# A change to a kernel

A Trainium2 kernel in Tile. Each change is traced through the code before it is run; then its result is given, and at the end why.

## The inputs

From the reference program:

~~~python
D_MODEL = 1024
BATCH = 1
SEQ = 256
DEPTH = 1
PLE_DIM = 256
EPS = 1e-6
SSD_HEADS = 16
SSD_HEAD_DIM = 64
SSD_INNER = SSD_HEADS * SSD_HEAD_DIM
SSD_GROUPS = 2
SSD_STATE = 64
SSD_CONV = 4
SSD_CHUNK = 128
SSD_CONV_CH = SSD_INNER + 2 * SSD_GROUPS * SSD_STATE
ATT_HEADS = 16
ATT_HEAD_DIM = 64
ATT_INNER = ATT_HEADS * ATT_HEAD_DIM
MOBA_BLOCK = 256
MOBA_TOPK = 3
MOBA_QCHUNK = 16
ROPE_THETA = 10000.0
IN_SPLITS = (SSD_INNER, SSD_CONV_CH, SSD_HEADS, ATT_INNER, ATT_INNER, ATT_INNER, D_MODEL, D_MODEL)
IN_WIDTH = 7440
N_GROUPS = 4
EXPERTS_PER_GROUP = 8
TOPK_IN_GROUP = 2
D_EXPERT = 256
kernel_name = "hybrid_ssd_moba_hiermoe_block"
~~~

The reference program's inputs, by name, type and shape:

~~~text
x: float32 [1, 256, 1024]
p: float32 [1, 1, 256, 256]
positions: int32 [1, 256]
attn_norm_w: float32 [1, 1024]
w_in: float32 [1, 1024, 7440]
conv_w: float32 [1, 4, 1280]
conv_b: float32 [1, 1280]
dt_bias: float32 [1, 16]
a_log: float32 [1, 16]
d_skip: float32 [1, 16]
ssd_norm_w: float32 [1, 1024]
w_ssd_out: float32 [1, 1024, 1024]
w_attn_out: float32 [1, 1024, 1024]
w_out: float32 [1, 1024, 1024]
moe_norm_w: float32 [1, 1024]
w_router_group: float32 [1, 1024, 4]
b_router_group: float32 [1, 4]
w_router_expert: float32 [1, 1024, 32]
b_router_expert: float32 [1, 32]
w_exp_gate: float32 [1, 4, 8, 1024, 256]
w_exp_up: float32 [1, 4, 8, 1024, 256]
w_exp_down: float32 [1, 4, 8, 256, 1024]
ple_norm_w: float32 [1, 1024]
w_ple: float32 [1, 256, 1024]
w_ple_gate: float32 [1, 1024, 1024]
final_norm_w: float32 [1024]
~~~

## The kernel

This version passes the check below. Parts that the changes do not touch are left out, as marked.

~~~python
from collections import deque
import numpy as np
import concourse.bass as bass
import concourse.tile as tile
from concourse import mybir
from concourse.bass import ds
F32 = mybir.dt.float32
F32R = mybir.dt.float32r
BF16 = mybir.dt.bfloat16
I32 = mybir.dt.int32
U32 = mybir.dt.uint32
AF = mybir.ActivationFunctionType
OP = mybir.AluOpType
AX = mybir.AxisListType
ET = mybir.EngineType
PSUM = bass.MemoryType.PSUM
DRAM = bass.MemoryType.DRAM
P = 128
D = 1024
S = 256
NT = S // P
NK = D // P
NE = 32
CAP = 32
PREFETCH = {117: 2, 133: 4, 149: 2, 153: 2, 161: 2, 165: 2}
SPLIT_AHEAD = 2
SPLIT_UNTIL = 28
LOAD_AHEAD = 4
LOAD_UNTIL = 24
NPRE = 16
FIRST = 1
NF1 = (3, 0)
NT1 = (5, 0)
SPLIT_FIRST = 60
PLE_AT = 84
NRING = 19
NROUND = S // CAP
MAXOV = 16
EPS = 1e-6
NPAGE = 23
NQUART = 6
BIG = -1.0e30
MAGIC = 12582912.0
IN_CHUNKS = (
    [("t0", 2304, 464), ("bc", 2048, 256), ("x0", 1024, 512), ("x1", 1536, 512)]
    + [(f"t{i}", 2304 + 464 + 448 * (i - 1), 448) for i in range(1, 6)]
    + [("t6", 5008, 384)]
    + [("z0", 0, 512), ("z1", 512, 512)]
    + [("gs0", 5392, 512), ("gs1", 5904, 512), ("ga0", 6416, 512), ("ga1", 6928, 512)]
)
CST = {}
_o = 0
for _n, _w in (("ident", 128), ("tris", 128), ("ones", 128), ("slot1", 32), ("io32", 32), ("gid", 32), ("io16", 16),
               ("eid", 1), ("r32", 8)):
    CST[_n] = (_o, _w)
    _o += _w
CSTW = _o
CSA = {}
_o = 0
# ... lines 60 to 62 left out
CSAW = _o
PAR = {}
# ... lines 65 to 69 left out
PARW = _o
# ... lines 71 to 83 left out
def split_row_blocks(w, cols):
    out = []
    for c0, cw in cols:
        for h in range(2):
            out.append(w[h * 512:(h + 1) * 512, c0:c0 + cw].reshape(4, P, cw).transpose(1, 0, 2).reshape(-1))
    return np.concatenate(out)
def feature_cols(v):
    return v.reshape(-1, P).T
def lay_out(a):
# ... lines 93 to 96 left out
    def put(n, v):
        m, d = (CST, c) if n in CST else (CSA, ca)
        d[:, m[n][0]:m[n][0] + m[n][1]] = v
    put("ident", np.eye(P))
    put("triu", i[:, None] <= i[None, :])
    put("tris", i[:, None] < i[None, :])
# ... lines 103 to 109 left out
    put("eid", i[:, None])
    put("r32", CAP * np.arange(1, 9))
    f = lambda n: np.asarray(a[n])[0]
    par = np.concatenate([
# ... lines 114 to 124 left out
    return {
# ... lines 126 to 132 left out
        "anw": f("attn_norm_w")[None],
        "fnw": np.asarray(a["final_norm_w"])[None],
        "wr": wr.reshape(P, NK, 36),
        "w_in": split_row_blocks(f("w_in"), [(c0, cw) for _, c0, cw in IN_CHUNKS]),
# ... lines 137 to 145 left out
def build(tc, nc, A, out):
    from contextlib import ExitStack
    with ExitStack() as ctx:
        ctx.enter_context(tc.manual_schedule(engines={ET.SP}))
        emit(ctx, tc, nc, A, out)
def emit(ctx, tc, nc, A, out):
    V, SC, PE, G, SP = nc.vector, nc.scalar, nc.tensor, nc.gpsimd, nc.sync
    kp = ctx.enter_context(tc.tile_pool(name="keep", bufs=1))
    sm = ctx.enter_context(tc.tile_pool(name="small", bufs=2))
    pgp = ctx.enter_context(tc.tile_pool(name="pages", bufs=NPAGE))
    qp = ctx.enter_context(tc.tile_pool(name="quarter", bufs=NQUART))
    psp = ctx.enter_context(tc.tile_pool(name="psum", bufs=1, space=PSUM))
    drp = ctx.enter_context(tc.tile_pool(name="dram", bufs=1, space=DRAM))
    def pg(shape, name, dt=F32):
        return pgp.tile([P] + shape, dt, tag="pg", name=name)
    def qt(shape, name, dt=F32):
        return qp.tile([P] + shape, dt, tag="qt", name=name)
    def acc(name, n=2):
        return [psp.tile([P, 512], F32, tag="acc", name=f"{name}_{i}", bufs=4) for i in range(n)]
    def ps1(shape, name, parts=P, dt=F32):
        return psp.tile([parts] + shape, dt, tag="s", name=name, bufs=2)
    def ps2(shape, name, parts=P, dt=F32):
        return psp.tile([parts] + shape, dt, tag="pt", name=name, bufs=1)
    def ps3(shape, name, parts=P):
        return psp.tile([parts] + shape, F32, tag="o", name=name, bufs=1)
    mm = lambda o, l, r, start, stop: PE.matmul(o, l, r, start=start, stop=stop, skip_group_check=True)
    def mmh(o, l, r, start, stop):
        with tc.high_priority(offset=FIRST):
            mm(o, l, r, start, stop)
    def late(f):
        return lambda *a, **k: tc.keep_in_program_order(f(*a, **k))
    cst = kp.tile([P, CSTW], F32, name="cst")
    par = kp.tile([P, PARW], F32, name="par")
    C = lambda n: cst[:, CST[n][0]:CST[n][0] + CST[n][1]]
    R = lambda n: par[:, PAR[n][0]:PAR[n][0] + PAR[n][1]]
    x_sb = pg([NT, D], "x_sb")
    early = pg([2048], "early")
    E_ = lambda n: early[:, CSA[n][0]:CSA[n][0] + CSA[n][1]]
    eo = [CSAW]
    def et(shape, parts=P):
        n = int(np.prod(shape))
        a = early[0:parts, eo[0]:eo[0] + n]
        eo[0] += n
        assert eo[0] <= 2048
        if len(shape) == 1:
            return a
        names = "abcd"[:len(shape)]
        return a.rearrange(f"p ({' '.join(names)}) -> p {' '.join(names)}", **dict(zip(names, shape)))
    xn = pg([NT, D], "xn")
    anb = pg([D], "anb")
    spread = lambda n: bass.AP(tensor=A[n].tensor, offset=A[n].offset, ap=[[0, P], [1, D]])
    SP.dma_start(x_sb[:, 0, :], A["x"][0:P, :])
    SP.dma_start(anb, spread("anw"))
    SP.dma_start(cst, A["cst"])
    SP.dma_start(par, A["par"])
    ident = C("ident")
    blocks = []
    off = 0
    for n, c0, cw in IN_CHUNKS:
        for h in range(2):
            blocks.append((n, h, "w_in", off, cw))
            off += P * 4 * cw
    for src in ("w_so", "w_ao"):
        for c in range(2):
            for h in range(2):
                blocks.append((f"{src}{c}", h, src, (c * 2 + h) * P * 2048, 512))
    for h in range(2):
        for c in range(2):
            blocks.append((f"w_o{c}", h, "w_o", (c * 2 + h) * P * 2048, 512))
    raws, his, los = {}, {}, {}
    def w_load(b):
        n, h, src, off, cw = blocks[b]
        t = pg([4, cw], f"wr{b}")
        raws[b] = t
        tf = t.rearrange("p k c -> p (k c)")
        for o, n in ((0, 2 * cw), (2 * cw, 2 * cw)) if b == 0 else ((0, 4 * cw),):
            SP.dma_start(tf[:, o:o + n], bass.AP(tensor=A[src].tensor, offset=A[src].offset + off + o,
                                                 ap=[[4 * cw, P], [1, n]]))
            if b == 0 and o == 0:
                SP.dma_start(x_sb[:, 1, :], A["x"][P:2 * P, :])
    def split(hi, lo, raw, pieces, scales=None):
        n = raw.shape[1]
        if scales is not None:
            for i in range(n):
                sc = scales[:, i:i + 1]
# ... lines 231 to 238 left out
    def w_split(b):
        cw = blocks[b][4]
        his[b], los[b] = pg([4, cw], f"wh{b}", F32R), pg([4, cw], f"wl{b}", F32R)
        with tc.high_priority(offset=SPLIT_FIRST if b > 2 else 1):
            split(his[b], los[b], raws.pop(b), 4 if b < 2 else 2)
    w_load(0)
    w_load(1)
    pos_i = kp.tile([P, NT], I32, name="pos_i")
    SP.dma_start(pos_i, A["pos"])
    rank_c = kp.tile([P, 2 * P], BF16, name="rank_c")
    SP.dma_start(rank_c, A["rank_c"])
    SP.dma_start(early[:, 0:CSAW], A["csa"])
    mhalf = kp.tile([P, 4], F32, name="mhalf")
    G.memset(mhalf, -0.5)
    def rms_inv(ss, n, scale, eps, name, E=V):
        v = sm.tile([P, n], F32, name="v" + name, tag="rv")
        r = sm.tile([P, n], F32, name="r" + name, tag="rr")
        E.tensor_scalar(v, ss, scale, eps, op0=OP.mult, op1=OP.add)
        G.tensor_tensor(r, v, mhalf[:, 0:n], op=OP.pow)
        return r
# ... lines 259 to 261 left out
    def norm_factor(t):
        ss = sm.tile([P, 1], F32, name=f"ss{t}", tag="ss")
        if t:
            for j in range(2):
                s = slice(512 * j, 512 * j + 512)
                G.tensor_tensor(xn[:, t, s], x_sb[:, t, s], anb[:, s], op=OP.mult)
        SC.activation(sq1 if t else xn[:, t, :], x_sb[:, t, :], AF.Square, accum_out=ss)
        inv1[t] = rms_inv(ss, 1, 1.0 / D, EPS, f"a{t}", G if t else V)
    def norm_transpose(t):
        ts_ = slice(t * P, (t + 1) * P)
        for j in range(2):
            s = slice(512 * j, 512 * j + 512)
            if t:
                SC.activation(xn[:, t, s], xn[:, t, s], AF.Copy, scale=inv1[t])
            else:
                V.scalar_tensor_tensor(xn[:, t, s], x_sb[:, t, s], inv1[t], anb[:, s], op0=OP.mult, op1=OP.mult)
        for j in range(2):
            pt = ps1([4, P], f"hTp{t}{j}")
            for k4 in range(4):
                k = 4 * j + k4
                PE.transpose(pt[:, k4, :], xn[:, t, k * P:(k + 1) * P], ident)
            ks = slice(4 * j, 4 * j + 4)
            SC.copy(hT_hi[:, ks, ts_], pt)
            V.tensor_tensor(hT_lo[:, ks, ts_], pt, hT_hi[:, ks, ts_].bitcast(F32), op=OP.subtract)
    start = tc.manual_schedule(engines={ET.PE, ET.Activation, ET.DVE})
    start.__enter__()
    norm_factor(0)
    norm_transpose(0)
    cwh = et([50])
    CW = lambda tap, f: cwh[:, tap * 10 + f:tap * 10 + f + 1]
    CB = lambda f: cwh[:, 40 + f:41 + f]
    trig = {}
    def emit_trig():
        W = NT * 32
# ... lines 296 to 301 left out
        posf = sm.tile([P, NT], F32, name="posf", tag="posf")
# ... lines 303 to 307 left out
        V.tensor_tensor(a12[:, 1], ang, a1, op=OP.subtract)
        for c, part in enumerate(two_over_pi_parts()):
            V.tensor_scalar(pr[:, c], a12.rearrange("p a w -> p (a w)"), part, None, op0=OP.mult)
        V.tensor_scalar(rd, pr, MAGIC, MAGIC, op0=OP.add, op1=OP.subtract)
        V.tensor_tensor(pr, pr, rd, op=OP.subtract)
        V.tensor_reduce(fr, pr.rearrange("p c (a w) -> p w (c a)", a=2), axis=AX.X, op=OP.add)
        for i, sh in enumerate((0.25, 0.0)):
            V.tensor_scalar(q[:, i], fr, sh, None, op0=OP.add)
        V.tensor_scalar(r2, q, MAGIC, MAGIC, op0=OP.add, op1=OP.subtract)
        V.tensor_tensor(q, q, r2, op=OP.subtract)
        V.tensor_scalar(q, q, 0.4999999, -0.4999999, op0=OP.min, op1=OP.max)
        cs = et([NT, 64])
        sn = et([NT, 64])
        for i, dst in enumerate((cs, sn)):
            SC.activation(dst[:, :, 32:64], q[:, i].rearrange("p (t f) -> p t f", t=NT), AF.Sin, scale=2.0 * np.pi)
        V.tensor_copy(cs[:, :, 0:32], cs[:, :, 32:64])
        V.tensor_scalar(sn[:, :, 0:32], sn[:, :, 32:64], -1.0, None, op0=OP.mult)
        trig["cs"], trig["sn"] = cs, sn
    T = {}
    def fm_chunk(b0, nf, rhs_hi, rhs_lo, name):
        ps = [t.rearrange("p (f s) -> p f s", f=2) for t in acc(name, nf // 2)]
        for h in range(2):
            ensure(b0 + h)
            hi, lo = his[b0 + h], los[b0 + h]
            for k4 in range(4):
                k = 4 * h + k4
                for f in range(nf):
                    fs = slice(f * P, (f + 1) * P)
                    st = k == 0 and f % 2 == 0
                    o = ps[f // 2][:, f % 2, :]
                    mmh(o, hi[:, k4, fs], rhs_hi[:, k, :], st, False)
                    mmh(o, hi[:, k4, fs], rhs_lo[:, k, :], False, False)
                    mmh(o, lo[:, k4, fs], rhs_hi[:, k, :], False, k == NK - 1)
                yield
            his.pop(b0 + h), los.pop(b0 + h)
        T[name] = ps
    def tm_chunk(b0, cw, name):
        ps = acc(name)
        order = [(h, t) for h in range(2) for t in range(NT)]
        for h, t in sorted(order, key=lambda a: a[1]) if b0 == 0 else order:
            ensure(b0 + h, 0 if b0 == 0 and t == 0 else None)
            hi, lo = his[b0 + h], los[b0 + h]
            for k4 in range(4):
                k = 4 * h + k4
                ts_ = slice(t * P, (t + 1) * P)
                o = ps[t][:, 0:cw]
                mmh(o, hT_hi[:, k, ts_], hi[:, k4, :], k == 0, False)
                mmh(o, hT_hi[:, k, ts_], lo[:, k4, :], False, False)
                mmh(o, hT_lo[:, k, ts_], hi[:, k4, :], False, k == NK - 1)
                if k4 % 2:
                    yield
                if b0 == 0 and (k, t) == NF1:
                    norm_factor(1)
                if b0 == 0 and (k, t) == NT1:
                    norm_transpose(1)
            if t == NT - 1:
# ... lines 364 to 366 left out
    def ensure(b, ahead=None):
        if ahead is None:
            ahead = SPLIT_AHEAD if b < SPLIT_UNTIL else 1
        while splitted[0] <= min(b + ahead, len(blocks) - 1):
            while loaded[0] <= min(splitted[0] + (LOAD_AHEAD if b < LOAD_UNTIL else 1), len(blocks) - 1):
                w_load(loaded[0])
                loaded[0] += 1
            w_split(splitted[0])
            splitted[0] += 1
    def conv_silu(ps, raw, u, f0, nf, name):
        for i in range(nf // 2):
            SC.copy(raw[:, 2 * i:2 * i + 2], ps[i])
        for f in range(nf):
            SC.activation(u[:, f, :], ps[f // 2][:, f % 2, :], AF.Identity, scale=CW(3, f0 + f), bias=CB(f0 + f))
        for f in range(nf):
            for d in (1, 2, 3):
                V.scalar_tensor_tensor(u[:, f, d:S], raw[:, f, 0:S - d], CW(3 - d, f0 + f), u[:, f, d:S],
                                       op0=OP.mult, op1=OP.add)
        SC.activation(raw, u, AF.Tanh)
        V.scalar_tensor_tensor(u, raw, 1.0, u, op0=OP.add, op1=OP.mult)
    def ev_bc():
        ssd_s = pg([4, 512], "ssd_s")
        T["ssd_s"] = ssd_s
        raw = ssd_s[:, 0].rearrange("p (f s) -> p f s", f=2)
        T["bc"] = ssd_s[:, 1].rearrange("p (f s) -> p f s", f=2)
        conv_silu(T.pop("ps_bc"), raw, T["bc"], 8, 2, "bc")
    def ev_x(c):
        if c == 0:
            T["xraw"] = pg([NK, S], "xraw")
            T["xs"] = pg([NK, S], "xsT")
        s = slice(4 * c, 4 * c + 4)
        conv_silu(T.pop(f"ps_x{c}"), T["xraw"][:, s], T["xs"][:, s], 4 * c, 4, f"x{c}")
        if c == 1:
            T.pop("xraw")
# ... lines 401 to 418 left out
    def ev_z(c):
        ps = T.pop(f"ps_z{c}")
        if c == 0:
            T["gz"] = pg([NK, S], "gz")
        for i in range(2):
            g = T["gz"][:, 4 * c + 2 * i:4 * c + 2 * i + 2]
            SC.activation(g, ps[i], AF.Tanh, scale=0.5)
            V.scalar_tensor_tensor(g, g, 1.0, ps[i], op0=OP.add, op1=OP.mult)
    def ev_g(n, c):
        ps = T.pop(f"ps_{n}{c}")
        if c == 0:
            T["t" + n] = pg([NK, S], "t" + n)
        for i in range(2):
            SC.activation(T["t" + n][:, 4 * c + 2 * i:4 * c + 2 * i + 2], ps[i], AF.Tanh, scale=0.5)
# ... lines 433 to 438 left out
        SC.activation(u, ab, AF.Exp, scale=-1.0)
        V.tensor_scalar(d, u, 2.0, None, op0=OP.add)
        V.reciprocal(d, d)
        V.tensor_tensor(s, u, d, op=OP.mult)
        V.tensor_tensor(z, s, s, op=OP.mult)
# ... lines 444 to 446 left out
        V.scalar_tensor_tensor(q, q, 2.0, s, op0=OP.add, op1=OP.mult)
# ... lines 448 to 454 left out
    def ssd():
# ... lines 456 to 473 left out
        scr = drp.tile([16, NT, P], F32, name="scr")
        SP.dma_start(scr, acT)
        LT = []
# ... lines 477 to 497 left out
        for c in range(NT):
            for j in range(2):
                px = ps1([4, P], f"xtok{c}{j}")
                for f in range(4):
                    PE.transpose(px[:, f, :], xs[:, 4 * j + f, c * P:(c + 1) * P], ident)
                V.tensor_tensor(Xdt[:, c, 512 * j:512 * j + 512].rearrange("p (h d) -> p h d", d=64),
                                px.rearrange("p f (a d) -> p (f a) d", d=64),
                                dt[:, c, 8 * j:8 * j + 8, None].to_broadcast([P, 8, 64]), op=OP.mult)
                yield
        XC = pg([NT, D], "XC")
# ... lines 508 to 551 left out
    def ssd_norm():
        y, gz = T.pop("xs"), T.pop("gz")
        pss = ps2([2, NT, 64], "ssq")
        for g in range(2):
            s = slice(4 * g, 4 * g + 4)
            V.tensor_tensor(y[:, s], y[:, s], gz[:, s], op=OP.mult)
            SC.activation(gz[:, s], y[:, s], AF.Square)
            sr = qt([S], f"sr{g}")
            V.tensor_reduce(sr, gz[:, s].rearrange("p f t -> p t f"), axis=AX.X, op=OP.add)
            yield
            for t in range(NT):
                mm(pss[:, g, t, :], sr[:, t * P:(t + 1) * P], C("ones")[:, 0:64], True, True)
        sc_ = sm.tile([P, 4], F32, name="ssqc", bufs=1)
        V.tensor_copy(sc_.rearrange("p (g t) -> p g t", g=2), pss[:, :, :, 0])
        inv = rms_inv(sc_, 4, 1.0 / 512, 4 * EPS, "ssd")
        for _ in range(3):
            yield
        pib = ps1([4, P], "invb")
        for j in range(4):
            PE.transpose(pib[:, j, :], inv[:, j:j + 1].to_broadcast([P, P]), ident)
        hi, lo = pg([NK, S], "yn_hi", F32R), pg([NK, S], "yn_lo", F32R)
        for f in range(NK):
# ... lines 574 to 582 left out
    def rope(w):
        src = T.pop(w)
        dst = pg([NK, S], f"rT{w}")
        for t in range(NT):
            xv = src[:, t, :].rearrange("p (h d) -> p h d", d=64)
            tt = pg([2, 16, 64], f"ro{w}{t}")
            t1, t2 = tt[:, 0], tt[:, 1]
# ... lines 590 to 597 left out
            for j in range(2):
                pt = ps2([4, P], f"rt{w}{t}{j}")
                for f in range(4):
                    PE.transpose(pt[:, f, :], t1f[:, (4 * j + f) * P:(4 * j + f + 1) * P], ident)
                SC.copy(dst[:, 4 * j:4 * j + 4, t * P:(t + 1) * P], pt)
                yield
        T[f"r{w}"] = dst
    cm0 = E_("cmask")
    cm1 = early[:, CSA["zero"][0]:CSA["zero"][0] + 256]
    def attention():
        qT, kT, v = T.pop("r0"), T.pop("r1"), T.pop(2)
        OT_hi, OT_lo = pg([NK, S], "OT_hi", F32R), pg([NK, S], "OT_lo", F32R)
        H = 16
        pexp, ptT, po = {}, {}, {}
        def scores(h):
            f, b = h // 2, slice(64 * (h % 2), 64 * (h % 2) + 64)
# ... lines 614 to 616 left out
            m = sm.tile([P, 2], F32, name=f"m{h}", tag="m", bufs=3)
            sm_ = qt([3 * P], f"sm{h}")
            V.tensor_tensor_reduce(out=sm_[:, 0:P], in0=s[:, 0:P], in1=cm0, scale=1.0, scalar=-3.0e38, op0=OP.add, op1=OP.max, accum_out=m[:, 0:1])
            V.tensor_tensor_reduce(out=sm_[:, P:], in0=s[:, P:], in1=cm1, scale=1.0, scalar=-3.0e38, op0=OP.add, op1=OP.max, accum_out=m[:, 1:2])
            nm = sm.tile([P, 2], F32, name=f"nm{h}", tag="nm", bufs=3)
            V.tensor_scalar(nm, m, -0.125, None, op0=OP.mult)
            e = qt([3 * P], f"e{h}")
            su = sm.tile([P, 2], F32, name=f"su{h}", tag="su", bufs=3)
            SC.activation(e[:, 0:P], sm_[:, 0:P], AF.Exp, scale=0.125, bias=nm[:, 0:1], accum_out=su[:, 0:1])
            SC.activation(e[:, P:], sm_[:, P:], AF.Exp, scale=0.125, bias=nm[:, 1:2], accum_out=su[:, 1:2])
            V.reciprocal(su, su)
            V.tensor_scalar(e[:, 0:P], e[:, 0:P], su[:, 0:1], None, op0=OP.mult)
            V.tensor_scalar(e[:, P:], e[:, P:], su[:, 1:2], None, op0=OP.mult)
            pexp[h] = e
        def trans(h):
            e = pexp.pop(h)
            pt = ps2([3, P], f"eT{h}")
            for j in range(3):
                PE.transpose(pt[:, j, :], e[:, j * P:(j + 1) * P], ident)
            t = qt([3, P], f"eTs{h}")
            (SC.copy if h % 2 else V.tensor_copy)(t, pt)
            ptT[h] = t
        def pv(f):
            o = ps3([S], f"o{f}")
            for j in range(2):
                for hh in range(2):
                    h = 2 * f + hh
                    t = ptT[h].rearrange("p a b -> p (a b)")
                    r = (0, S) if j == 0 else (S, 3 * P)
                    mm(o[64 * hh:64 * hh + 64, j * P:S], v[:, j, 64 * h:64 * h + 64], t[:, r[0]:r[1]], j == 0, j == 1)
            for hh in range(2):
                ptT.pop(2 * f + hh)
            SC.copy(OT_hi[:, f, :], o)
            V.tensor_tensor(OT_lo[:, f, :], o, OT_hi[:, f, :].bitcast(F32), op=OP.subtract)
        for h in range(H + 3):
# ... lines 652 to 654 left out
            if 0 <= h - 1 < H:
                trans(h - 1)
                yield
            if h >= 3 and h % 2:
                pv((h - 3) // 2)
                yield
        T["OT_hi"], T["OT_lo"] = OT_hi, OT_lo
    EW = {}
    nload = [0]
    def expert_load():
        i = nload[0]
        if i >= 3 * NE:
            return
        nload[0] += 1
        q, r = divmod(i, 12)
        e, w = 4 * q + r % 4, "gud"[r // 4]
        if w == "d":
            t = pg([2, D], f"wd{e}")
            SP.dma_start(t, A["w_d"][e].rearrange("(p c) d -> p c d", c=2))
        else:
            t = pg([NK, 256], f"w{w}{e}")
            SP.dma_start(t, A["w_" + w][e].rearrange("(p k) f -> p k f", k=NK))
        EW[w, e] = t
    sides = deque()
    def step(n=1):
        for _ in range(n):
            while sides:
                try:
                    next(sides[0])
                    break
                except StopIteration:
                    sides.popleft()
    step_no = [0]
    PRE = PREFETCH
    def run(gen, rate=1):
        for _ in gen:
            step(rate)
            step_no[0] += 1
            for _ in range(PRE.get(step_no[0], 0)):
                expert_load()
    b = 0
    T["dtv"] = kp.tile([P, NT, 16], F32, name="dtv")
    for n, c0, cw in IN_CHUNKS:
        if n[0] == "t":
            run(tm_chunk(b, cw, "ps_" + n))
            if n == "t0":
                xn = anb = None
                start.__exit__(None, None, None)
        else:
            run(fm_chunk(b, cw // P, hT_hi, hT_lo, "ps_" + n))
        b += 2
# ... lines 706 to 723 left out
        elif n[0] == "z":
            ev_z(int(n[1]))
            if n == "z1":
                sides.appendleft(ssd_norm())
        else:
            ev_g(n[:2], int(n[2]))
    hT_hi = hT_lo = None
    for c in range(2):
        run(fm_chunk(b, 4, T["yn_hi"], T["yn_lo"], f"ps_so{c}"))
        b += 2
        for i, ps in enumerate(T.pop(f"ps_so{c}")):
            o = T["tgs"][:, 4 * c + 2 * i:4 * c + 2 * i + 2]
            V.scalar_tensor_tensor(o, o, 1.0, ps, op0=OP.add, op1=OP.mult)
# ... lines 737 to 740 left out
    for c in range(2):
        run(fm_chunk(b, 4, T["OT_hi"], T["OT_lo"], f"ps_ao{c}"))
        b += 2
        ta, ts_ = T["tga"], T["tgs"]
        for i, ps in enumerate(T.pop(f"ps_ao{c}")):
            s = slice(4 * c + 2 * i, 4 * c + 2 * i + 2)
            V.scalar_tensor_tensor(ta[:, s], ta[:, s], 1.0, ps, op0=OP.add, op1=OP.mult)
# ... lines 748 to 750 left out
    for n in ("tga", "tgs", "OT_hi", "OT_lo"):
        T.pop(n)
    wrw = qt([NK, 64], "wrw")
    G.memset(wrw, 0.0)
    SP.dma_start(wrw[:, :, 0:36], A["wr"])
# ... lines 756 to 758 left out
    def out_proj():
        for h, c, t in [(h, c, t) for h in range(2) for c in range(2) for t in range(NT)]:
            bb = b + 2 * h + c
            ensure(bb)
            hi, lo = his[bb], los[bb]
            for k4 in range(4):
                k = 4 * h + k4
                o = pso(t, c)
                ts_ = slice(t * P, (t + 1) * P)
                mm(o, mT_hi[:, k, ts_], hi[:, k4, :], k == 0, False)
                mm(o, mT_hi[:, k, ts_], lo[:, k4, :], False, False)
                mm(o, mT_lo[:, k, ts_], hi[:, k4, :], False, k == NK - 1)
                if k4 % 2:
                    yield
            if t == NT - 1:
# ... lines 774 to 777 left out
    lg = kp.tile([P, NT, 40], F32, name="lg")
    G.memset(lg[:, :, 4:8], BIG)
    mk = kp.tile([P, NT, NE], BF16, name="mk")
    comb = kp.tile([P, NT, NE], F32, name="comb")
    rk1 = kp.tile([P, NT, NE], F32, name="rk1")
    fac = kp.tile([P, NT, 2], F32, name="fac")
    xmT = pg([NK, S], "xmT")
    xm_hi, xm_lo = pg([NT, D], "xm_hi", F32R), pg([NT, D], "xm_lo", F32R)
    def tn(shape, name, dt=F32):
        return sm.tile([P] + shape, dt, name=name, tag=name.rstrip("01"), bufs=2)
    later, plgs, invm = [], [], []
    for t in range(NT):
        ts_ = slice(t * P, (t + 1) * P)
        ssm = tn([2], f"ssm{t}")
        plg = (ps2 if t else ps3)([64], f"plg{t}")
        for c in range(2):
            s = slice(512 * c, 512 * c + 512)
            V.scalar_tensor_tensor(x_sb[:, t, s], pso(t, c), 0.5, x_sb[:, t, s], op0=OP.mult, op1=OP.add)
            SC.activation(pso(t, c), x_sb[:, t, s], AF.Square, accum_out=ssm[:, c:c + 1])
            SC.copy(xm_hi[:, t, s], x_sb[:, t, s])
            V.tensor_tensor(xm_lo[:, t, s], x_sb[:, t, s], xm_hi[:, t, s].bitcast(F32), op=OP.subtract)
        for j in range(2):
            pt = ps1([4, P], f"xmT{t}{j}")
            for k4 in range(4):
                PE.transpose(pt[:, k4, :], x_sb[:, t, 4 * j + k4::NK], ident)
            (SC.copy if j else V.tensor_copy)(xmT[:, 4 * j:4 * j + 4, ts_], pt)
        for k in range(NK):
            mm(plg, xmT[:, k, ts_], wrw[:, k, :], k == 0, k == NK - 1)
# ... lines 806 to 811 left out
    for t in range(NT):
        plg, inv = plgs[t], invm[t]
        V.scalar_tensor_tensor(lg[:, t, 0:4], plg[:, 0:4], inv, R("br")[:, 0:4], op0=OP.mult, op1=OP.add)
        V.scalar_tensor_tensor(lg[:, t, 8:40], plg[:, 4:36], inv, R("br")[:, 4:36], op0=OP.mult, op1=OP.add)
        g8, gi = tn([8], f"g8{t}"), tn([8], f"gi{t}", U32)
        V.max(g8, lg[:, t, 0:8])
# ... lines 818 to 826 left out
        V.scalar_tensor_tensor(mk[:, t, :], C("io32"), ei[:, 1:2], oh1, op0=OP.is_equal, op1=OP.add)
        prk = (ps2 if t else ps3)([NE], f"prk{t}")
        if t:
            mm(prk, onesb, mk[:, 0, :], True, False)
        mm(prk, trisb, mk[:, t, :], t == 0, True)
        V.scalar_tensor_tensor(rk1[:, t, :], prk, 1.0, mk[:, t, :], op0=OP.add, op1=OP.mult)
        def combine(t=t, g8=g8, e8=e8, ei=ei, oh1=oh1):
            ng = tn([1], f"ng{t}")
            V.tensor_scalar(ng, g8[:, 0:1], -1.0, None, op0=OP.mult)
            ge, gs = tn([4], f"ge{t}"), tn([1], f"gs{t}")
            SC.activation(ge, lg[:, t, 0:4], AF.Exp, bias=ng, accum_out=gs)
            d2 = tn([1], f"dd{t}")
            V.tensor_tensor(d2, e8[:, 1:2], e8[:, 0:1], op=OP.subtract)
            SC.activation(d2, d2, AF.Exp)
            V.scalar_tensor_tensor(gs, d2, 1.0, gs, op0=OP.add, op1=OP.mult)
            w = tn([2], f"ww{t}")
            V.reciprocal(w[:, 0:1], gs)
            V.tensor_tensor(w[:, 1:2], d2, w[:, 0:1], op=OP.mult)
            oh2 = tn([NE], f"oh2{t}")
            V.tensor_tensor(oh2, mk[:, t, :], oh1, op=OP.subtract)
            V.tensor_scalar(oh2, oh2, w[:, 1:2], None, op0=OP.mult)
            V.scalar_tensor_tensor(comb[:, t, :], oh1, w[:, 0:1], oh2, op0=OP.mult, op1=OP.add)
        later.append(combine)
    plgs = None
    xmT = pso = psos = None
    def gather(dst, rhs_of, n, name):
        for j in range(4):
            pgt = acc(f"gat{name}{j}", 1)[0][:, 0:2 * n].rearrange("p (k n) -> p k n", k=2)
            for t in range(NT):
                for k2 in range(2):
                    for i, src in enumerate((xm_hi, xm_lo)):
                        mm(pgt[:, k2, :], src[:, t, 2 * j + k2::NK], rhs_of(t), t + k2 + i == 0,
                           t == NT - 1 and i == 1)
            for k2 in range(2):
                k = 2 * j + k2
                if j % 2:
                    SC.activation(dst[:, k, :], pgt[:, k2, :], AF.Copy, scale=R("mnw")[:, k:k + 1])
                else:
                    V.tensor_scalar(dst[:, k, :], pgt[:, k2, :], R("mnw")[:, k:k + 1], None, op0=OP.mult)
    def factors(sel, n, name):
        pf = ps3([2], "pf" + name, parts=n)
        for t in range(NT):
            mm(pf, sel(t).bitcast(F32), fac[:, t, :], t == 0, t == NT - 1)
        f = sm.tile([P, 2], F32, name="f" + name, tag="f", bufs=2)
        V.tensor_copy(f[0:n], pf)
        return f
    def hidden(pgu, f, n, name):
        hq = qt([512], "hq" + name)
        hd = hq[:, 0:256]
        SC.activation(hd[0:n], pgu[:, 0:256], AF.Tanh, scale=f[0:n, 0:1])
        V.scalar_tensor_tensor(hd[0:n], hd[0:n], 1.0, pgu[:, 0:256], op0=OP.add, op1=OP.mult)
        V.scalar_tensor_tensor(hd[0:n], hd[0:n], f[0:n, 1:2], pgu[:, 256:512], op0=OP.mult, op1=OP.mult)
        pt = ps2([2, n], "hdT" + name)
        for c in range(2):
            PE.transpose(pt[:, c, :], hd[0:n, c::2], ident[0:n, 0:n])
        hT = hq[:, 256:512].rearrange("p (c n) -> p c n", c=2)
        SC.copy(hT[:, :, 0:n], pt)
        return hT
    def weights_T(sq, n, name):
        pw = ps2([NT, P], "swT" + name, parts=n)
        for t in range(NT):
            PE.transpose(pw[:, t, :], sq[:, t * n:(t + 1) * n], ident)
        sw = sq[:, 256:512].rearrange("p (t n) -> p t n", t=NT)
        SC.copy(sw[0:n], pw)
        return sw
    def scatter(sw, y, n, name):
        for t in range(NT):
            for c, po in enumerate(acc(f"sca{name}{t}")):
                s = slice(512 * c, 512 * c + 512)
                mm(po, sw[0:n, t, :], y[c][0:n], True, True)
                V.tensor_tensor(x_sb[:, t, s], x_sb[:, t, s], po, op=OP.add)
    hTg = {}
    def gather_pair(q):
        g = pg([NK, 256], f"hTg{q}")
        sel = qt([NT, 8, CAP], f"sel{q}", F32R)
        for t in range(NT):
            V.tensor_tensor(sel[:, t], rk1[:, t, 4 * q:4 * q + 8, None].to_broadcast([P, 8, CAP]),
                            C("slot1")[:, None, :].to_broadcast([P, 8, CAP]), op=OP.is_equal)
        gather(g, lambda t: sel[:, t].rearrange("p e c -> p (e c)"), 256, str(q))
        hTg[q], hTg[q + 1] = (g, sel), (g, sel)
    def quad(q):
        if q % 2 == 0:
            gather_pair(q)
        g, sel = hTg.pop(q)
        sel = sel[:, :, 4 * (q % 2):4 * (q % 2) + 4, :]
        o0 = P * (q % 2)
        es = range(4 * q, 4 * q + 4)
        pgu = ps1([512], f"gu{q}")
        for i, w in enumerate("gu"):
            for k in range(NK):
                for j, e in enumerate(es):
                    mm(pgu[32 * j:32 * j + 32, 256 * i:256 * i + 256], g[:, k, o0 + 32 * j:o0 + 32 * j + 32],
                       EW[w, e][:, k, :], k == 0, k == NK - 1)
            for e in es:
                EW.pop((w, e))
            prefetch(4)
        sq = qt([512], f"selw{q}")
        for t in range(NT):
            V.tensor_tensor(sq[:, t * P:(t + 1) * P].rearrange("p (e c) -> p e c", e=4), sel[:, t].bitcast(F32),
                            comb[:, t, 4 * q:4 * q + 4, None].to_broadcast([P, 4, CAP]), op=OP.mult)
        sw = weights_T(sq, P, str(q))
        f = factors(lambda t: sel[:, t].rearrange("p e c -> p (e c)"), P, str(q))
        hT = hidden(pgu, f, P, str(q))
        py = acc(f"py{q}")
        for js in ((0, 1, 2, 3),) if q < 7 else ((0, 1, 2), (3,)):
            for c in range(2):
                for n in range(2):
                    for j in js:
                        mm(py[n][32 * j:32 * j + 32, :], hT[:, c, 32 * j:32 * j + 32],
                           EW["d", 4 * q + j][:, c, 512 * n:512 * n + 512], c == 0, c == 1)
        for e in es:
            EW.pop(("d", e))
        prefetch(4)
        y = [qt([512], f"ye{q}{c}") for c in range(2)]
        for c in range(2):
            (V.tensor_copy if c else SC.copy)(y[c], py[c])
        scatter(sw, y, P, str(q))
    PG_ORDER = [(0, 0), (0, 1), (1, 0), (1, 1)]
    pgraw, tail = [], {}
    def ple_load():
        tail["pin"] = qt([NT, 256], "pin")
        SP.dma_start(tail["pin"], A["p"].rearrange("(t p) f -> p t f", p=P))
        tail["wple"] = pg([2, D], "wple")
        SP.dma_start(tail["wple"], A["w_ple"].rearrange("(k p) d -> p k d", p=P))
    def ple_gate_load():
        for kh, c in PG_ORDER:
            raw = pg([4, 512], f"pgr{kh}{c}")
            SP.dma_start(raw.rearrange("p k c -> p (k c)"),
                         bass.AP(tensor=A["w_pg"].tensor, offset=A["w_pg"].offset + (2 * c + kh) * P * 2048,
                                 ap=[[2048, P], [1, 2048]]))
            pgraw.append(raw)
        tail["fnw"] = pg([D], "fnwb")
        SP.dma_start(tail["fnw"], spread("fnw"))
    def prefetch(n):
        for _ in range(n):
            if nload[0] < 3 * NE:
                expert_load()
                if nload[0] == PLE_AT:
                    ple_load()
                if nload[0] == 3 * NE:
                    ple_gate_load()
    def overflow_rounds():
        pc = ps3([NE], "ocount", parts=1)
        for t in range(NT):
            mm(pc, onesb[:, 0:1], mk[:, t, :], t == 0, t == NT - 1)
        more = qt([512], "omore")[0:1, 0:8 * NE].rearrange("p (e r) -> p e r", r=8)
        total = tn([1], "ototal")[0:1]
        V.tensor_tensor(more, pc[:, :, None].to_broadcast([1, NE, 8]),
                        C("r32")[0:1, None, :].to_broadcast([1, NE, 8]), op=OP.is_gt)
        V.tensor_reduce(total, more.rearrange("p e r -> p (e r)"), axis=AX.X, op=OP.add)
        nov_i = kp.tile([1, 1], I32, name="nov")
        V.tensor_copy(nov_i, total)
        nov = nc.values_load(nov_i, min_val=0, max_val=MAXOV - 1,
                             skip_runtime_bounds_check_because="512 choices fill at most 15 rounds beyond the first")
        with tc.For_i(0, nov, 1) as it:
            pc = ps2([1], "ocnt", parts=NE)
            for t in range(NT):
                mm(pc, mk[:, t, :], onesb[:, 0:1], t == 0, t == NT - 1)
            ind = tn([8], "oind")[0:NE]
            cnt = tn([1], "ocn")[0:NE]
            V.tensor_copy(cnt, pc)
            V.tensor_scalar(ind, C("r32")[0:NE], cnt, None, op0=OP.is_lt)
            ext = tn([1], "oext")[0:NE]
            V.tensor_reduce(ext, ind, axis=AX.X, op=OP.add)
            pb = ps2([1], "obase", parts=NE)
            mm(pb, C("tris")[0:NE, 0:NE], ext, True, True)
            base = tn([1], "obs")[0:NE]
            V.tensor_copy(base, pb)
            posr = tn([8], "opos")[0:NE]
            V.tensor_scalar(posr, C("io16")[0:NE, 0:8], base, None, op0=OP.add)
            oh = qt([512], "ooh")[0:NE, 0:8 * MAXOV].rearrange("p (r i) -> p r i", r=8)
            V.tensor_tensor(oh, C("io16")[0:NE, None, :].to_broadcast([NE, 8, MAXOV]),
                            posr[:, :, None].to_broadcast([NE, 8, MAXOV]), op=OP.is_equal)
            V.tensor_tensor(oh, oh, ind[:, :, None].to_broadcast([NE, 8, MAXOV]), op=OP.mult)
            rhs = tn([2 * MAXOV], "orhs")[0:NE]
            V.tensor_reduce(rhs[:, 0:MAXOV], oh.rearrange("p r i -> p i r"), axis=AX.X, op=OP.add)
            V.tensor_scalar(rhs[:, 0:MAXOV], rhs[:, 0:MAXOV], C("eid")[0:NE], None, op0=OP.mult)
            V.tensor_tensor(oh, oh, C("r32")[0:NE, :, None].to_broadcast([NE, 8, MAXOV]), op=OP.mult)
            V.tensor_reduce(rhs[:, MAXOV:2 * MAXOV], oh.rearrange("p r i -> p i r"), axis=AX.X, op=OP.add)
            pl = ps2([2 * MAXOV], "olist")
            mm(pl, C("ones")[0:NE, :], rhs, True, True)
            lst = kp.tile([P, 2 * MAXOV], F32, name="olst")
            V.tensor_copy(lst, pl)
            lsi = kp.tile([1, 2 * MAXOV], I32, name="olsi")
            V.tensor_copy(lsi, pl[0:1, :])
            e = nc.values_load(lsi[0:1, ds(it, 1)], engines=[ET.SP, ET.DVE], min_val=0, max_val=NE - 1,
                               skip_runtime_bounds_check_because="an index of an expert")
            ow = pg([2048], "ow")
            wgu, wd = ow.rearrange("p (k f) -> p k f", k=NK), ow.rearrange("p (c d) -> p c d", c=2)
            cur = sm.tile([P, NT, 2], F32, name="ocur", bufs=1)
            off = sm.tile([P, 1], F32, name="ooff", bufs=1)
            V.tensor_copy(off, lst[:, ds(it + MAXOV, 1)])
            V.tensor_copy(cur[:, :, 0:1], rk1[:, :, ds(e, 1)])
            V.tensor_copy(cur[:, :, 1:2], comb[:, :, ds(e, 1)])
            so = sm.tile([P, NT, CAP], F32R, name="oso", bufs=1)
            sow = qt([512], "osow")
            slots = sm.tile([P, CAP], F32, name="oslt", bufs=1)
            V.tensor_scalar(slots, C("slot1"), off, None, op0=OP.add)
            for t in range(NT):
                V.tensor_scalar(so[:, t], slots, cur[:, t, 0:1], None, op0=OP.is_equal)
                V.tensor_scalar(sow[:, t * CAP:(t + 1) * CAP], so[:, t].bitcast(F32), cur[:, t, 1:2], None, op0=OP.mult)
            g = qt([NK, CAP], "ohTg")
            gather(g, lambda t: so[:, t], CAP, "o")
            pgu = ps1([512], "guo", parts=CAP)
            for i, w in enumerate(("w_g", "w_u")):
                SP.dma_start(wgu, A[w][ds(e, 1)].rearrange("a (p k) f -> p (a k) f", k=NK))
                for k in range(NK):
                    mm(pgu[:, 256 * i:256 * i + 256], g[:, k, :], wgu[:, k, :], k == 0, k == NK - 1)
            SP.dma_start(wd, A["w_d"][ds(e, 1)].rearrange("a (p c) d -> p (a c) d", c=2))
            sw = weights_T(sow, CAP, "o")
            f = factors(lambda t: so[:, t], CAP, "o")
            hT = hidden(pgu, f, CAP, "o")
            y = [qt([512], f"yo{c}") for c in range(2)]
            for n in range(2):
                s = slice(512 * n, 512 * n + 512)
                py = ps1([512], f"pyo{n}", parts=CAP)
                for c in range(2):
                    mm(py, hT[:, c, 0:CAP], wd[:, c, s], c == 0, c == 1)
                SC.copy(y[n][0:CAP], py)
            scatter(sw, y, CAP, "o")
    prefetch(NPRE - nload[0])
    while later:
        later.pop(0)()
    overflow_rounds()
    prefetch(NRING - nload[0])
    for q in range(7):
        quad(q)
    pin, wple = tail["pin"], tail.pop("wple")
    ppt = ps2([2, S], "ppT")
    for k in range(2):
        for t in range(NT):
            PE.transpose(ppt[:, k, t * P:(t + 1) * P], pin[:, t, k * P:(k + 1) * P], ident)
    pT = qt([2, S], "pT")
    SC.copy(pT, ppt)
    pe_ = pg([NT, D], "pemb")
    for t in range(NT):
        for c in range(2):
            s = slice(512 * c, 512 * c + 512)
            pp = ps3([512], f"pp{t}{c}")
            for k in range(2):
                mm(pp, pT[:, k, t * P:(t + 1) * P], wple[:, k, s], k == 0, k == 1)
            SC.activation(pe_[:, t, s], pp, AF.Copy, scale=0.5)
    wple = None
    quad(7)
    x3_hi, x3_lo = pg([NK, S], "x3_hi", F32R), pg([NK, S], "x3_lo", F32R)
    inv3 = []
    junk = pg([NT, D], "junk3")
    for t in range(NT):
        ts_ = slice(t * P, (t + 1) * P)
        for j in range(2):
            pt = ps1([4, P], f"x3T{t}{j}")
            for k4 in range(4):
                k = 4 * j + k4
                PE.transpose(pt[:, k4, :], x_sb[:, t, k * P:(k + 1) * P], ident)
            ks = slice(4 * j, 4 * j + 4)
            SC.copy(x3_hi[:, ks, ts_], pt)
            V.tensor_tensor(x3_lo[:, ks, ts_], pt, x3_hi[:, ks, ts_].bitcast(F32), op=OP.subtract)
    gw = []
    for i, (kh, c) in enumerate(PG_ORDER):
        hi, lo = pg([4, 512], f"pgh{i}", F32R), pg([4, 512], f"pgl{i}", F32R)
        split(hi, lo, pgraw[i], 4, R("pnw")[:, 4 * kh:4 * kh + 4])
        gw.append((hi, lo))
    for t in range(NT):
        ss = tn([1], f"ss3{t}")
        SC.activation(junk[:, t, :], x_sb[:, t, :], AF.Square, accum_out=ss)
        inv = rms_inv(ss, 1, 1.0 / D, EPS, f"p{t}")
        hinv = tn([1], f"hinv{t}")
        V.tensor_scalar(hinv, inv, 0.5, None, op0=OP.mult)
        inv3.append(hinv)
    fnw = tail["fnw"]
    for t in range(NT):
        pgate = acc(f"pgate{t}")
        ts_ = slice(t * P, (t + 1) * P)
        for kh, c in PG_ORDER if t == 0 else sorted(PG_ORDER, key=lambda b: b[1]):
            hi, lo = gw[PG_ORDER.index((kh, c))]
            o = pgate[c]
            for k4 in range(4):
                k = 4 * kh + k4
                mm(o, x3_hi[:, k, ts_], hi[:, k4, :], k == 0, False)
                mm(o, x3_hi[:, k, ts_], lo[:, k4, :], False, False)
                mm(o, x3_lo[:, k, ts_], hi[:, k4, :], False, k == NK - 1)
        ss = tn([2], f"ssf{t}")
        fin = pg([2, D], f"fin{t}")
        for c in range(2):
            s = slice(512 * c, 512 * c + 512)
            th = fin[:, 0, s]
            SC.activation(th, pgate[c], AF.Tanh, scale=inv3[t])
            V.scalar_tensor_tensor(th, th, 1.0, pe_[:, t, s], op0=OP.add, op1=OP.mult)
            V.tensor_tensor(x_sb[:, t, s], x_sb[:, t, s], th, op=OP.add)
            SC.activation(th, x_sb[:, t, s], AF.Square, accum_out=ss[:, c:c + 1])
        st = tn([1], f"sst{t}")
        V.tensor_tensor(st, ss[:, 0:1], ss[:, 1:2], op=OP.add)
        inv = rms_inv(st, 1, 1.0 / D, EPS, f"f{t}")
        for c in range(2):
            s = slice(512 * c, 512 * c + 512)
            V.scalar_tensor_tensor(fin[:, 1, s], x_sb[:, t, s], inv, fnw[:, s], op0=OP.mult, op1=OP.mult)
            SP.dma_start(out[t * P:(t + 1) * P, s], fin[:, 1, s])
def kernel(**inputs):
    import concourse.bacc as bacc
    from concourse.bass_utils import run_bass_kernel_spmd
    nc = bacc.Bacc("TRN2", target_bir_lowering=False, num_devices=1)
    arrays = lay_out(inputs)
    aps = {n: nc.dram_tensor("in_" + n, v.shape, mybir.dt.from_np(v.dtype), kind="ExternalInput").ap()
           for n, v in arrays.items()}
    out = nc.dram_tensor("out", (S, D), F32, kind="ExternalOutput").ap()
    with tile.TileContext(nc, schedule_with_timeline_sim=True) as tc:
        build(tc, nc, aps, out)
    r = run_bass_kernel_spmd(nc, [{"in_" + n: np.ascontiguousarray(v) for n, v in arrays.items()}], core_ids=[0])
    return r.results[0]["out"].reshape(1, S, D)
~~~

## The check

Each version is built for the chip and then run in the instruction-level simulator with its race detector on. The run must end, and the outputs must be finite and agree with the reference within bounds. A version can fail by a data race, a semaphore race, a deadlock, NaN or inf, wrong values, a read of memory that it has not written, or a refusal by the build. The simulator fills memory that was never written with NaN and refuses most reads of bytes that still belong to an earlier tile. Tile gives a tile its slot at its first write; tiles of one tag take their slots in the order in which the code first writes them, while other ready work may be reordered; a deadlock over slots is found when the kernel is built.

## Change 1, to the kernel above

~~~diff
--- before.py
+++ after.py
@@ -850,13 +850,15 @@
     plgs = None
     xmT = pso = psos = None
     def gather(dst, rhs_of, n, name):
+        whole = xm_lo is None
         for j in range(4):
             pgt = acc(f"gat{name}{j}", 1)[0][:, 0:2 * n].rearrange("p (k n) -> p k n", k=2)
             for t in range(NT):
                 for k2 in range(2):
-                    for i, src in enumerate((xm_hi, xm_lo)):
-                        mm(pgt[:, k2, :], src[:, t, 2 * j + k2::NK], rhs_of(t), t + k2 + i == 0,
-                           t == NT - 1 and i == 1)
+                    for i, src in enumerate((x_sb,) if whole else (xm_hi, xm_lo)):
+                        sel = rhs_of(t)
+                        mm(pgt[:, k2, :], src[:, t, 2 * j + k2::NK], sel.bitcast(F32) if whole else sel,
+                           t + k2 + i == 0, t == NT - 1 and (whole or i == 1))
             for k2 in range(2):
                 k = 2 * j + k2
                 if j % 2:
@@ -894,16 +896,25 @@
             for c, po in enumerate(acc(f"sca{name}{t}")):
                 s = slice(512 * c, 512 * c + 512)
                 mm(po, sw[0:n, t, :], y[c][0:n], True, True)
-                V.tensor_tensor(x_sb[:, t, s], x_sb[:, t, s], po, op=OP.add)
+                V.tensor_tensor(y_sb[:, t, s], y_sb[:, t, s], po, op=OP.add)
     hTg = {}
     def gather_pair(q):
+        nonlocal xm_hi, xm_lo, y_sb
         g = pg([NK, 256], f"hTg{q}")
         sel = qt([NT, 8, CAP], f"sel{q}", F32R)
         for t in range(NT):
             V.tensor_tensor(sel[:, t], rk1[:, t, 4 * q:4 * q + 8, None].to_broadcast([P, 8, CAP]),
                             C("slot1")[:, None, :].to_broadcast([P, 8, CAP]), op=OP.is_equal)
         gather(g, lambda t: sel[:, t].rearrange("p e c -> p (e c)"), 256, str(q))
+        if q == 0:
+            xm_hi = xm_lo = None
+            y_sb = pg([NT, D], "y_sb")
+            for t in range(NT):
+                V.tensor_copy(y_sb[:, t], x_sb[:, t])
+            overflow_rounds()
+            prefetch(NRING - nload[0])
         hTg[q], hTg[q + 1] = (g, sel), (g, sel)
+    y_sb = None
     def quad(q):
         if q % 2 == 0:
             gather_pair(q)
@@ -1047,8 +1058,6 @@
     prefetch(NPRE - nload[0])
     while later:
         later.pop(0)()
-    overflow_rounds()
-    prefetch(NRING - nload[0])
     for q in range(7):
         quad(q)
     pin, wple = tail["pin"], tail.pop("wple")
@@ -1077,7 +1086,7 @@
             pt = ps1([4, P], f"x3T{t}{j}")
             for k4 in range(4):
                 k = 4 * j + k4
-                PE.transpose(pt[:, k4, :], x_sb[:, t, k * P:(k + 1) * P], ident)
+                PE.transpose(pt[:, k4, :], y_sb[:, t, k * P:(k + 1) * P], ident)
             ks = slice(4 * j, 4 * j + 4)
             SC.copy(x3_hi[:, ks, ts_], pt)
             V.tensor_tensor(x3_lo[:, ks, ts_], pt, x3_hi[:, ks, ts_].bitcast(F32), op=OP.subtract)
@@ -1088,7 +1097,7 @@
         gw.append((hi, lo))
     for t in range(NT):
         ss = tn([1], f"ss3{t}")
-        SC.activation(junk[:, t, :], x_sb[:, t, :], AF.Square, accum_out=ss)
+        SC.activation(junk[:, t, :], y_sb[:, t, :], AF.Square, accum_out=ss)
         inv = rms_inv(ss, 1, 1.0 / D, EPS, f"p{t}")
         hinv = tn([1], f"hinv{t}")
         V.tensor_scalar(hinv, inv, 0.5, None, op0=OP.mult)
@@ -1112,14 +1121,14 @@
             th = fin[:, 0, s]
             SC.activation(th, pgate[c], AF.Tanh, scale=inv3[t])
             V.scalar_tensor_tensor(th, th, 1.0, pe_[:, t, s], op0=OP.add, op1=OP.mult)
-            V.tensor_tensor(x_sb[:, t, s], x_sb[:, t, s], th, op=OP.add)
-            SC.activation(th, x_sb[:, t, s], AF.Square, accum_out=ss[:, c:c + 1])
+            V.tensor_tensor(y_sb[:, t, s], y_sb[:, t, s], th, op=OP.add)
+            SC.activation(th, y_sb[:, t, s], AF.Square, accum_out=ss[:, c:c + 1])
         st = tn([1], f"sst{t}")
         V.tensor_tensor(st, ss[:, 0:1], ss[:, 1:2], op=OP.add)
         inv = rms_inv(st, 1, 1.0 / D, EPS, f"f{t}")
         for c in range(2):
             s = slice(512 * c, 512 * c + 512)
-            V.scalar_tensor_tensor(fin[:, 1, s], x_sb[:, t, s], inv, fnw[:, s], op0=OP.mult, op1=OP.mult)
+            V.scalar_tensor_tensor(fin[:, 1, s], y_sb[:, t, s], inv, fnw[:, s], op0=OP.mult, op1=OP.mult)
             SP.dma_start(out[t * P:(t + 1) * P, s], fin[:, 1, s])
 def kernel(**inputs):
     import concourse.bacc as bacc
~~~

### Trace

1. The diff, in order.
 - `gather` gains `whole = xm_lo is None`. When it is set, the stationary operand is `x_sb` alone and the selector is bitcast to F32, with a new stop flag. It uses one bank of tag "acc" for each j.
 - `scatter` accumulates into `y_sb` instead of `x_sb`.
 - `gather_pair` declares three names nonlocal. At q == 0, after its gather, it drops `xm_hi`/`xm_lo`, makes page `y_sb`, copies `x_sb` into it, and calls `overflow_rounds()` and `prefetch(NRING - nload[0])`.
 - `y_sb = None` is added in `emit`.
 - The overflow call and prefetch before the quad loop are removed.
 - The transposes, square, final add and final scale read `y_sb`.

2. Names. `nonlocal xm_hi, xm_lo, y_sb` needs bindings in `emit`. They come from `xm_hi, xm_lo = pg(...)` and from `y_sb = None`, which runs when the definitions are laid down, before any `quad`. `gather` and `scatter` read the same cells when called. `overflow_rounds` and `prefetch` are bound before `for q in range(7)`. The new local `sel` in `gather` does not disturb `lambda t: sel[:, t]...`, which closes over `gather_pair`'s own `sel`. No unbound name remains.

3. First gather, q = 0. `xm_lo` is still a tile, so `whole` is False and the sources are `(xm_hi, xm_lo)`. Per j there are 2·2·2 = 8 matmuls into one bank, with start at t=k2=i=0 and stop at t=1, i=1 for each k2. This matches the old code.

4. Later gathers (overflow, q = 2, 4, 6). Now i is only 0. For j=0 the order is (t,k2) = (0,0) start, (0,1), (1,0) stop, (1,1) stop. Is column half k2=1 begun without a start flag? The Trainium skill's PSUM page says the first matmul's flag clears the written bits of the whole 2 KiB bank on its quadrants. The (0,1) matmul therefore finds clear bits in its columns and overwrites, and (1,1) adds. The output covers 128 partitions, so all four quadrants are cleared. Width is 2n = 512 fp32 for n=256, exactly one bank, and 64 for CAP. The flags hold.

5. Operand types. `x_sb[:, t, 2*j+k2::NK]` is F32, 128 columns at step 8, partitions from dim 0. The `xmT` transposes already slice `x_sb` that way. The moving operand is the F32R selector bitcast to F32: `factors` applies the same bitcast to the same lambda, and the overflow `so[:, t]` is bitcast for `sow`. Both operands are F32, with 256 or 32 moving columns, within 512. Legal on TensorE.

6. Values. Is x_sb the right source? Formerly hi + lo stood for x before the experts, because scatter changed `x_sb`. Now nothing writes `x_sb` after the mid-block add `x_sb = pso*0.5 + x_sb`: scatter and the tail both go to `y_sb`. So `x_sb` stays the pre-expert x for q = 2, 4, 6 and every overflow trip. The selector entries are 0 and 1, so the product is x itself, no less exact than hi + lo. `fac` still comes from that x.

7. `y_sb` before its first read. `V.tensor_copy(y_sb[:, t], x_sb[:, t])` runs for t = 0, 1 and covers [2, 1024] whole. The first scatter is in overflow, or in quad 0 if `nov` is 0, and both follow in code. The copy is SBUF to SBUF in one dtype on VectorE; Tile tracks the dependency on the earlier writes of `x_sb` and the later read-modify-writes. Every later consumer of the expert result should name `y_sb`: the x3 transposes, the `junk` square, the add, its square and the final multiply all do. No printed line after `quad` reads `x_sb` expecting the sum.

8. Pages, 23 slots. `sum(PREFETCH)` is 14, and `prefetch(NPRE - nload[0])` brings it to 16. At the q = 0 gather: x_sb, xm_hi, xm_lo, hTg0 and 16 weights = 20. After the drop: x_sb, y_sb, hTg0, 16 weights = 19, and `ow` makes 20. Does y_sb get a slot only after xm is released? Even with both still held, 20 + 1 = 21 fits, and `ow` 22; xm's last readers precede the loop. After the loop three loads give 19 weights, so 19 + x_sb + y_sb + hTg0 = 22. Formerly the same point held x_sb, xm_hi, xm_lo, hTg0 and 19 = 23. The peak falls by one, so a remaining early page could not deadlock this where the old code fitted.

9. Later pages. Quads 0 to 7 pop four and prefetch four as before; hTg2 follows the last use of hTg0. At the tail the old version held x_sb, plus xm_hi and xm_lo if names keep tiles alive. The new one holds y_sb, plus x_sb by the same rule. That is 1 against 1, or 2 against 3. No growth.

10. Quarter slots, 6. Here something has grown: `sel0` is now live across `overflow_rounds`, because quads 0 and 1 read it afterwards. First writes in order: sel0, omore, ooh, osow, ohTg, hqo, yo0, yo1. `omore` ends at the `total` reduce and `ooh` at the second `rhs` reduce. Up to `ohTg`, holding everything gives sel0, omore, ooh, osow, ohTg = 5. `hqo` makes 6. yo0 needs a slot: omore or ooh has long since had its last reader, and neither depends on anything later. At yo1 the live set is sel0, osow, hqo, yo0, yo1 = 5, with ohTg at most a sixth. Nothing waits on a tile that waits on it. The next trip reuses the slots after scatter's reads.

11. PSUM tags in the moved block. "acc" has 4 buffers: gather's banks are evacuated by ACT or DVE into hTg0 before overflow asks for more. "o" and "pt" have one buffer each: `ocount`, `ocnt`, `obase`, `olist`, `swTo`, `pfo` and `hdTo` each end at a copy. `ps1` is untouched at q = 0, since `gu0` comes after `gather_pair` returns. No accumulation group spans the loop.

12. Removed block. The old call gave `nov` and loads 17 to 19 before quad 0. Both still come before `gu0`, which needs loads 1 to 8, and `d` 9 to 12; all 12 lie within the first 16. `comb` and `rk1`, read in the loop, are written beforehand: `later` is emptied before `quad(0)`. On SP, the three loads after the loop wait only for pages free by step 8, so the queue does not block the loop's weight loads, which come earlier in program order.

13. Weighing. The riskiest new access is `sel0` and `hTg0` held across the dynamic loop while overflow takes quarter slots; the six-slot count of step 10 closes it. Next is the single-source gather, closed by the bank-wide clear of step 4 and by `x_sb` no longer being written. The left-out parts all precede the change. No fault was found, so the forecast is a pass, with residual doubt about builder behaviour around the loop.

Verdict before the run: it passes the check (chance of passing: 88 in 100).

### Result

The version deadlocked.

~~~text
DeadlockException: Deadlock detected!
Tile ooh_3312 (needed by I-3285, BassTileLoopBlock from kernel.py::992) is waiting for a slot of tag 'qt' of pool 'quarter' (bufs=6); only 1 of that tag's slots is held (by sel0_3219), but this control-flow block can't start until as many are free as its body uses.
If the tiles on a line above must be live at the same time, raise bufs= for their tag or give some of them another tag.
  line 1141, in kernel: with tile.TileContext(nc, schedule_with_timeline_sim=True) as tc:
~~~

## Trying a fix

The message names `ooh`, needed by the loop block of `overflow_rounds`, tag 'qt' with bufs=6, and one slot held by `sel0`. The block must have all the slots that its body uses free before it starts. The body creates six such tiles: `ooh`, `osow`, `ohTg`, `hqo`, `yo0` and `yo1`. Change 1 moved the call into `gather_pair`, where `sel0` must survive for quads 0 and 1, so 1 + 6 = 7 exceeds 6. Step 10 credited reuse inside the body, which does not lower this requirement here. A repair has to let the body do with five. `ooh` needs 128 columns on 32 partitions. `osow` uses columns 0 to 63 and 256 to 511, so 64 to 191 are free. Sharing there needs no added SBUF, unlike a seventh slot, and leaves the new order intact.

~~~diff
--- before.py
+++ after.py
@@ -1006,5 +1006,6 @@
             posr = tn([8], "opos")[0:NE]
             V.tensor_scalar(posr, C("io16")[0:NE, 0:8], base, None, op0=OP.add)
-            oh = qt([512], "ooh")[0:NE, 0:8 * MAXOV].rearrange("p (r i) -> p r i", r=8)
+            sow = qt([512], "osow")
+            oh = sow[0:NE, 64:64 + 8 * MAXOV].rearrange("p (r i) -> p r i", r=8)
             V.tensor_tensor(oh, C("io16")[0:NE, None, :].to_broadcast([NE, 8, MAXOV]),
                             posr[:, :, None].to_broadcast([NE, 8, MAXOV]), op=OP.is_equal)
@@ -1031,5 +1032,4 @@
             V.tensor_copy(cur[:, :, 1:2], comb[:, :, ds(e, 1)])
             so = sm.tile([P, NT, CAP], F32R, name="oso", bufs=1)
-            sow = qt([512], "osow")
             slots = sm.tile([P, CAP], F32, name="oslt", bufs=1)
             V.tensor_scalar(slots, C("slot1"), off, None, op0=OP.add)
~~~

The body now creates five quarter tiles, and with `sel0` that makes exactly six. The one-hot table in columns 64 to 191 overlaps neither the selector weights nor their transposes, and every part is written before it is read. Pages before the loop are 19, plus one for `ow`, within 23. PSUM tags hold nothing new across the block. A second resource wait hidden by the first, or a slot kept longer than counted, remains possible, but a pass is likely. Chance of passing: 86 in 100.

The patched version passed the check.

The run confirms that five quarter tiles in the loop body fit beside `sel0`; the patched version was not run on a chip. The patch cures the fault for the check and keeps the order that the change wanted. It gives up only a separate tile: the one-hot table now keeps `osow` held from an earlier point, so `osow` occupies its slot longer. The body did not have to do with five, as the try says: the message also names a larger `bufs=` or another tag for some of the tiles, which would meet the count where SBUF has room.

## Why change 1 failed

By the message, this control-flow block starts only when its whole need in the tag is free, so a holder that its body does not use and whose last reader follows the loop is added to that need. `sel0` cannot be released first, because quads 0 and 1 read it afterwards. In the kernel before the change the loop ran before any `sel` existed, so all of the tag's slots were available to it.

On a chip. The build stops while the instructions are being ordered, so no program exists and nothing reaches a chip.

The trace in hindsight. Step 10 went to the right tag and then closed it wrongly. It said "yo0 needs a slot: omore or ooh has long since had its last reader", and counted at most six live tiles. It treated the loop body as straight-line code whose slots come back one after another while `sel0` keeps its own. It never asked what the block needs before it can start.

One of the body's `qt` calls is inside `hidden`, so it has to be counted through the call. The line `hTg[q], hTg[q + 1] = (g, sel), (g, sel)` keeps `sel0` for the later quad.

Step 11 is also false where it says `ps1` "is untouched at q = 0": the loop body calls `ps1([512], "guo", parts=CAP)` and again for `pyo`. The message does not blame that tag, and the patched version passed with those calls as they were. Step 11 also says that `ocount` ends at a copy, but its one reader is the `OP.is_gt` compare that writes `more`; this has no part in the fault. Step 13 rested on the count of step 10.

To carry over. When a dynamic loop is moved to a place where a tile of one of its tags is live across it, add that tile to the body's need in that tag and compare the sum with `bufs`, since by this message the block starts only when its whole need is free. To be safe, take as the body's need every tile of the tag that the body creates, up to `bufs`, with those that helpers such as `hidden` create.
